# Transformer block with gated recurrence, latent attention, gated feed-forward and norms

A Trainium2 kernel in Tile, and a series of changes to it. Each change is traced through the code, then its result is given.

The kernel runs one block over 512 latent tokens and 256 context tokens of width 1024: modulated norm, a two-direction gated recurrence per head, latent attention, output projection, gated feed-forward and a final norm. `make_unit` streams each weight unit by DMA into one of three `wf` slots, ScalarE rounds it to an F32R high part, VectorE subtracts to get the low part, and `mm3` adds three TensorE products into PSUM. The recurrence and the attention features are Python generators in `side`, and `tick` weaves their instructions between the projection matmuls. PSUM holds two double-bank `big` slots and four `sm` slots; SBUF pools on the left and right are released and replaced as phases end. Dependencies between instructions come from the framework's record of tile accesses, which also places every semaphore.

## The inputs

The reference program's inputs, by name, type and shape:

~~~text
x: float32 [1, 512, 1024]
c: float32 [1, 1024]
ctx: float32 [1, 256, 1024]
c_ctx: float32 [1024]
w_mod: float32 [1, 1024, 6144]
b_mod: float32 [1, 6144]
g_norm_mix: float32 [1, 1024]
g_norm_ffn: float32 [1, 1024]
w_in: float32 [1, 1024, 3136]
g_q_norm: float32 [1, 256]
w_uq: float32 [1, 256, 768]
g_kv_norm: float32 [1, 256]
w_ukv: float32 [1, 256, 1024]
lb_fwd: float32 [2, 512]
lb_bwd: float32 [2, 512]
g_hgrn_norm: float32 [1, 128]
w_out: float32 [1, 1024, 1024]
w_gate: float32 [1, 1024, 2816]
w_up: float32 [1, 1024, 2816]
w_down: float32 [1, 2816, 1024]
g_final: float32 [1024]
~~~

## The kernel

This version passes the check below. Parts that the changes do not touch are left out, as marked.

~~~python
import math
from contextlib import ExitStack
import numpy as np
import concourse.bass as bass
import concourse.tile as tile
from concourse import mybir
from concourse._compat import with_exitstack
F32 = mybir.dt.float32
F32R = mybir.dt.float32r
I32 = mybir.dt.int32
BF16 = mybir.dt.bfloat16
AF = mybir.ActivationFunctionType
ALU = mybir.AluOpType
AX = mybir.AxisListType
P = 128
DM = 1024
KT = DM // P
NL = 512
NC = 256
NT = NL + NC
NH = 4
CH = 64
NCH = NL // CH
DFF = 2816
FT = DFF // P
EPS = 1e-6
SCALE = 1.0 / math.sqrt(192.0)
UNIT = 1024
NW_IN = 25
VC = {}
# ... lines 31 to 35 left out
NVEC = _off
CC = {}
# ... lines 38 to 41 left out
NCST = _off
@with_exitstack
def block_kernel(ctx: ExitStack, tc: tile.TileContext, xT, ctxT, vec, cin, cst, msk, wm, wmt, wi, wqkv, wo, wgu, wd, out):
    nc = tc.nc
    def pool(name, side, bufs=1):
        return tc.alloc_tile_pool(name=name, bufs=bufs, side=side, reuse_waits="tile")
    psum = ctx.enter_context(tc.tile_pool(name="psum", bufs=4, space=bass.MemoryType.PSUM))
    uid = [0]
    def nm(s):
        uid[0] += 1
        return f"{s}_{uid[0]}"
    def big():
        return psum.tile([P, 2, 512], F32, tag="big", name=nm("big"), bufs=2)
    def sm():
        return psum.tile([P, 512], F32, tag="sm", name=nm("sm"), bufs=4)
    class prio:
        def __init__(self, n):
            self.n = n
        def __enter__(self):
            self.p = tc.cur_priority
            tc.cur_priority = max(0, self.p - self.n)
        def __exit__(self, *a):
            tc.cur_priority = max(self.p, tc.cur_priority + self.n)
    L0 = pool("L0", "left")
    cs = L0.tile([P, NCST], F32, name="cs")
    vc = L0.tile([P, NVEC], F32, name="vc")
    ones = L0.tile([P, P], F32, name="ones")
    epst = L0.tile([P, 1], F32, name="epst")
# ... lines 70 to 72 left out
    epst2 = L0.tile([P, 1], F32, name="epst2")
    def V(name):
        a, b = VC[name]
        return vc[:, a:b]
    def C(name):
        a, b = CC[name]
        return cs[:, a:b]
    ident = C("ident")
    units = []
    for u in range(NW_IN):
        units.append(("wi", wi[u], UNIT))
    for u in range(4):
        units.append(("wqkv", wqkv[u], UNIT) if u != 1 else ("wqkv", wqkv[u][:, : UNIT // 2], UNIT // 2))
    for u in range(8):
        units.append(("wo", wo[u], UNIT))
    for u in range(2 * FT):
        units.append(("wgu", wgu[u], UNIT))
    for n in range(KT):
        for part in range(3):
            w = UNIT if part < 2 else DFF - 2 * UNIT
            units.append(("wd", wd[n][:, part * UNIT : part * UNIT + w], w))
    made = []
    stage = {"pool": L0, "f": 3, "s": 3}
    def make_unit(i):
        kind, src, w = units[i]
        f = L0.tile([P, UNIT], F32, tag="wf", name=nm("wf"), bufs=3)
        nc.sync.dma_start(f[:, :w], src)
        if kind == "wo" and i >= WO0 + 4:
            hi = stage["pool"].tile([P, UNIT], F32R, tag="rh", name=nm("rh"), bufs=4)
            lo = stage["pool"].tile([P, UNIT], F32R, tag="rl", name=nm("rl"), bufs=4)
        elif i == GU0 + 3:
            hi = N2.tile([P, UNIT], F32R, tag="xh", name=nm("xh"), bufs=1)
            lo = N2.tile([P, UNIT], F32R, tag="xl", name=nm("xl"), bufs=1)
        else:
            hi = L0.tile([P, UNIT], F32R, tag="wh", name=nm("wh"), bufs=3)
            lo = L0.tile([P, UNIT], F32R, tag="wl", name=nm("wl"), bufs=3)
        nc.scalar.copy(hi[:, :w], f[:, :w])
        nc.vector.tensor_sub(lo[:, :w], f[:, :w], hi[:, :w].bitcast(F32))
        made.append((hi, lo))
    WO0 = NW_IN + 4
    GU0 = WO0 + 8
    WD0 = GU0 + 2 * FT
    def prefetch(n):
        while len(made) < min(n, len(units)):
            make_unit(len(made))
    def unit(i, ahead=2):
        prefetch(i + 1 + ahead)
        return made[i]
    def mm3(o, L, R, start, stop):
        (lh, ll), (rh, rl) = L, R
        nc.tensor.matmul(o, lh, rh, start=start, stop=False, skip_group_check=True)
        nc.tensor.matmul(o, lh, rl, start=False, stop=False, skip_group_check=True)
        nc.tensor.matmul(o, ll, rh, start=False, stop=stop, skip_group_check=True)
    def sl(t, f):
        return f(t[0]), f(t[1])
    side = []
    def tick(n=1):
        for _ in range(n):
            for g in list(side[:3]):
                if next(g, 1):
                    side.remove(g)
    def drain():
        while side:
            tick()
    def rstd_sums(sqs, ntok):
        nb = ntok // P
        pss = sm()
        for b in range(nb):
            for j, s in enumerate(sqs):
                nc.tensor.matmul(pss[:, 2 * b : 2 * b + 2], s[:, b * P : (b + 1) * P], ones[:, 0:2],
                                 start=(j == 0), stop=(j == len(sqs) - 1), skip_group_check=True)
        return pss[:, 0 : 2 * nb : 2], nb
    def newton(r, t, v, n):
        for _ in range(n):
            nc.vector.tensor_mul(t, r, r)
            nc.vector.scalar_tensor_tensor(t, t, -0.5, v, op0=ALU.mult, op1=ALU.mult)
            nc.vector.scalar_tensor_tensor(r, t, 1.5, r, op0=ALU.add, op1=ALU.mult)
    def rstd_cols(tp, sums, dim, fast=False):
        src, n = sums
        v = tp.tile([P, 8], F32, tag="rs_v", name=nm("rsv"), bufs=2)[:, :n]
        t = tp.tile([P, 8], F32, tag="rs_t", name=nm("rst"), bufs=2)[:, :n]
        r = tp.tile([P, 8], F32, tag="rs_r", name=nm("rsr"), bufs=2)[:, :n]
# ... lines 155 to 159 left out
        else:
            i = tp.tile([P, 8], I32, tag="rs_i", name=nm("rsi"), bufs=2)[:, :n]
# ... lines 162 to 166 left out
    def rstd_diag(tp, cols):
        r, nb = cols
        dg = tp.tile([P, 4, P], F32, tag="rs_d", name=nm("rsd"), bufs=1)
        for b in range(nb):
            if b % 2:
                nc.scalar.activation(dg[:, b, :], ident, AF.Copy, scale=r[:, b : b + 1])
            else:
                nc.vector.tensor_scalar(dg[:, b, :], ident, r[:, b : b + 1], None, op0=ALU.mult)
        return dg, nb
    def rstd_spread(diag):
        dg, nb = diag
        pb = sm()
        for b in range(nb):
            nc.tensor.matmul(pb[:, b * P : (b + 1) * P], ones, dg[:, b, :], start=True, stop=True,
                             skip_group_check=True)
        return pb
    def rstd_bcast(tp, sqs, ntok, dim, fast=False):
        return rstd_spread(rstd_diag(tp, rstd_cols(tp, rstd_sums(sqs, ntok), dim, fast)))
    D = pool("D", "right")
    E = pool("E", "right")
    sp256 = E.tile([P, 3, NC], F32, tag="kr", name="sp256", bufs=1)
    spk = E.tile([P, NT], F32, tag="kl", name="spk", bufs=1)
    n256 = [0]
    n512 = [0]
    def temp(n):
        if n == NL:
            n512[0] += 1
            if n512[0] % 3 == 0:
                return spk[:, :NL]
            return A.tile([P, n], F32, tag="t512", name=nm("t512"), bufs=2)
        n256[0] += 1
        return sp256[:, n256[0] % 3, :]
    wsp = []
    for p, tag, n in ((E, "eb", 3), (E, "ea", 2), (D, "da", 2), (D, "db", 2), (D, "dc", 2)):
        t = p.tile([P, n, UNIT], F32, tag=tag, name=nm("wms"), bufs=1)
        wsp += [t[:, i, :] for i in range(n)]
    B = pool("B", "right")
    hh = B.tile([P, KT, NL], F32R, name="hh")
    hl = B.tile([P, KT, NL], F32R, name="hl")
    gh = B.tile([P, KT, NC], F32R, name="gh")
    gl = B.tile([P, KT, NC], F32R, name="gl")
    A = pool("A", "right")
    xs = A.tile([P, KT, NL], F32, name="xs")
    xc = A.tile([P, KT, NC], F32, name="xc")
    csil = A.tile([P, KT, 32], F32, name="csil")
    nc.gpsimd.memset(csil, 0.0)
    ce = A.tile([P, 16], F32, name="ce")
# ... lines 214 to 217 left out
    def load_wm(n):
        while len(wms) < n:
            u = len(wms)
            f = wsp[u] if u < len(wsp) else A.tile([P, UNIT], F32, tag="wm", name=nm("wm"), bufs=5)
            nc.sync.dma_start(f, wm[u])
            wms.append(f)
# ... lines 224 to 237 left out
    lb = L0.tile([P, 8], F32, name="lb")
    oml = L0.tile([P, 8], F32, name="oml")
    lm = A.tile([P, 8], F32, name="lm")
    l0 = A.tile([P, 8], F32, name="l0")
    l1 = A.tile([P, 8], F32, name="l1")
# ... lines 243 to 252 left out
    dummy = A.tile([P, 1], F32, name="dummy")
    nc.scalar.activation(dummy, epst, AF.Sqrt)
    acl = A.tile([P, NL], F32, name="acl")
    acc = A.tile([P, NC], F32, name="acc")
    def squares(src, acc_, n):
        for k in range(KT):
            sq_ = temp(n) if k else acc_
            nc.scalar.activation(sq_, src[:, k, :], AF.Square)
            if k:
                nc.vector.tensor_add(acc_, acc_, sq_)
    squares(xs, acl, NL)
    rl, rc = acl, acc
    def modvec(k):
        ps = sm()
        for j in range(2):
            f = wms[2 * k + j]
            for kk in range(4):
                g = kk
                nc.tensor.matmul(ps[32 * g : 32 * g + 32, :256], csil[:, 4 * j + kk, :], f[:, kk * 256 : (kk + 1) * 256],
                                 start=(j == 0), stop=(j == 1), skip_group_check=True, tile_position=(0, 32 * g))
        sb = A.tile([P, 256], F32, tag="modsb", name=nm("modsb"), bufs=1) if k % 2 else spk[:, NL:]
        nc.vector.tensor_copy(sb, ps[:, :256])
        return sb
    def modsel(k, sb):
        p2 = sm()
        for j in range(2):
            nc.tensor.matmul(p2[:, 2 * j : 2 * j + 2], sb[:, j * P : (j + 1) * P], C("sel"), start=True, stop=True,
                             skip_group_check=True)
        ab = A.tile([P, 4], F32, tag="ab", name=nm("ab"), bufs=KT)
        nc.vector.tensor_scalar(ab[:, 0:2], p2[:, 0:2], bm[:, 8 + k : 9 + k], 1.0, op0=ALU.add, op1=ALU.add)
        nc.vector.tensor_scalar(ab[:, 0:2], ab[:, 0:2], V("gmix")[:, k : k + 1], None, op0=ALU.mult)
        nc.vector.tensor_scalar(ab[:, 2:4], p2[:, 2:4], bm[:, k : k + 1], None, op0=ALU.add)
        return ab
    def make_h(src, r, n, k, ab, j, oh, ol):
        t = temp(n)
        nc.vector.scalar_tensor_tensor(t, src[:, k, :], ab[:, j : j + 1], r, op0=ALU.mult, op1=ALU.mult)
        nc.scalar.activation(oh[:, k, :], t, AF.Identity, bias=ab[:, 2 + j : 3 + j])
        nc.vector.scalar_tensor_tensor(ol[:, k, :], t, ab[:, 2 + j : 3 + j], oh[:, k, :].bitcast(F32), op0=ALU.add,
                                       op1=ALU.subtract)
    bm = V("bmod")
    Cv = pool("Cv", "left")
    vt = Cv.tile([P, 6, 512], F32, name="vt")
    pw = sm()
    def warm(n):
        for _ in range(n):
            nc.tensor.matmul(pw[:, :P], ones, ones, start=True, stop=True, skip_group_check=True)
# ... lines 299 to 309 left out
    def g0_mm(k, tts):
        w = unit(k // 2, 2)
        R = sl(w, lambda t: t[:, (k % 2) * 512 : (k % 2) * 512 + 512])
        for tt in tts:
            if tt < 4:
                L = (hh[:, k, tt * P : (tt + 1) * P], hl[:, k, tt * P : (tt + 1) * P])
            else:
                L = (gh[:, k, (tt - 4) * P : (tt - 3) * P], gl[:, k, (tt - 4) * P : (tt - 3) * P])
            mm3(vacc[tt], L, R, k == 0, k == KT - 1)
# ... lines 319 to 352 left out
    onh = D.tile([P, NH, NL], F32R, tag="da", name="onh", bufs=1)
    onl = D.tile([P, NH, NL], F32R, tag="db", name="onl", bufs=1)
    shg = D.tile([P, NH, NL], F32, tag="dc", name="shg", bufs=1)
    krh = E.tile([P, NT], F32R, tag="kr", name="krh", bufs=1)
    krl = E.tile([P, NT], F32R, tag="kl", name="krl", bufs=1)
    cq = E.tile([P, 2, 2, NL], F32R, tag="ea", name="cq", bufs=1)
    ck = E.tile([P, 2, 2, NT], F32R, tag="eb", name="ck", bufs=1)
    cqh, cql, ckh, ckl = cq[:, 0], cq[:, 1], ck[:, 0], ck[:, 1]
    mod = L0.tile([P, 4, 8], F32, name="mod")
    scx = cs[:, CC["cos"][0] : CC["cos"][0] + DM]
    def late_mod(i):
        sc = scx
        f = L0.tile([P, UNIT], F32, tag="wf", name=nm("wl"), bufs=3)
        nc.sync.dma_start(f, wmt[i])
        acc = mod[:, i // 8, i % 8 : i % 8 + 1]
        nc.vector.scalar_tensor_tensor(f, f, 1.0, sc, op0=ALU.mult, op1=ALU.mult, accum_out=acc)
        if i % 8 == 7:
            nc.vector.tensor_add(mod[:, i // 8, :], mod[:, i // 8, :], bm[:, 16 + i - 7 : 17 + i])
    HG = pool("HG", "left")
    scs = HG.tile([P, DM], F32, tag="U", name="scs", bufs=2)
    nc.sync.dma_start(scx, cin.rearrange("(o c) -> o c", o=1).to_broadcast([P, DM]))
    nc.scalar.activation(scs, scx, AF.Sigmoid)
    nc.vector.tensor_mul(scx, scx, scs)
    mk = HG.tile([P, 2, P], I32, name="mk")
    reset = HG.tile([P, 16, 33], BF16, name="reset")
    nc.gpsimd.memset(reset, 0.0)
    nc.gpsimd.memset(reset[:, :, 0:1], 1.0)
    nc.sync.dma_start(mk, msk)
    fc = HG.tile([P, NC + 2], F32, name="fc")
    nc.gpsimd.memset(fc, 1.0)
    am = []
    for j in range(2):
        t = HG.tile([P, 4, P], F32, name=f"am{j}")
        nc.gpsimd.memset(t, 0.0)
        am.append(t)
    zr = HG.tile([P, P], F32R, name="zr")
    nc.gpsimd.memset(zr.bitcast(F32), 0.0)
    zc = zr.bitcast(BF16)
    def project(u, lat=True, ctx_=True, ahead=2):
        w = unit(u, ahead)
        ps = big()
        for k in range(KT):
            L = sl(w, lambda t: t[:, k * P : (k + 1) * P])
            if lat:
                mm3(ps[:, 0, :], L, (hh[:, k, :], hl[:, k, :]), k == 0, k == KT - 1)
            if ctx_:
                mm3(ps[:, 1, :NC], L, (gh[:, k, :], gl[:, k, :]), k == 0, k == KT - 1)
            if k in ((1, 4) if ctx_ else (3,)):
                tick()
        return ps.rearrange("p a b -> p (a b)")
    HU = 8
    def gates(h, d):
        ps = project(HU + 3 * h + 1 + d + (4 if h else 0))
        sg = HG.tile([P, NT], F32, tag="sg", name=nm("sg"), bufs=2)
        nc.scalar.activation(sg, ps[:, :NT], AF.Sigmoid)
        kk = HG.tile([P, NT], F32, tag="kk", name=nm("kk"), bufs=3)
        nc.scalar.activation(kk, ps[:, :NT], AF.Sigmoid, scale=-1.0)
        return sg, kk
    def hgrn_q(h):
        ps = project(HU + 3 * h + (4 if h else 0), ctx_=False)
        q = HG.tile([P, NL], F32, tag="q", name=nm("q"), bufs=2)
        nc.scalar.copy(q, ps[:, :NL])
        return q
    dirs = {}
    done = {-1, ("s2", -1, 1)}
    def hgrn_dir(h, d, sk, qd):
        sg, kk = sk
        while ("s2", h - 1 + d, 1 - d) not in done:
            yield
        col = d * 4 + h
        lbs, oms = lb[:, col : col + 1], oml[:, col : col + 1]
        s3 = sg[:, :NL].rearrange("p (c t) -> p c t", t=CH)
        G = HG.tile([P, 2, NCH, 33], F32, tag="G", name=nm("G"), bufs=1)
        nc.scalar.activation(G[:, 0], s3[:, :, 32::-1], AF.Identity, scale=oms, bias=lbs)
        nc.scalar.activation(G[:, 1], s3[:, :, 31:64], AF.Identity, scale=oms, bias=lbs)
        nc.scalar.activation(fc[:, 1 : NC + 1], sg[:, NL:NT], AF.Identity, scale=oms, bias=lbs)
        S = HG.tile([P, 2, NCH, 33], F32, tag="S", name=nm("S"), bufs=1)
        nc.vector.tensor_tensor_scan(S.rearrange("p a c t -> p (a c t)"), G.rearrange("p a c t -> p (a c t)"),
                                     reset.rearrange("p a t -> p (a t)"), 1.0, op0=ALU.mult, op1=ALU.max)
        W = HG.tile([P, NC], F32, tag="W", name=nm("W"), bufs=1)
# ... lines 433 to 438 left out
        I = G
# ... lines 440 to 445 left out
        qt = HG.tile([P, NCH, CH], F32, tag="qt", name=nm("qt"), bufs=2)
        q3 = q.rearrange("p (c t) -> p c t", t=CH)
        k3 = kk[:, :NL].rearrange("p (c t) -> p c t", t=CH)
        if d == 0:
            nc.vector.scalar_tensor_tensor(k3[:, :, 0:32], k3[:, :, 0:32], oms, S[:, 0, :, 31::-1], op0=ALU.mult, op1=ALU.mult)
# ... lines 451 to 460 left out
        er = HG.tile([P, 2, NCH], F32, tag="er", name=nm("er"), bufs=2)
        nc.scalar.copy(er[:, 0, :], elast)
        nc.vector.tensor_mul(er[:, 1, :], eref, elast)
        qg = HG.tile([P, NCH, CH], F32, tag="qg", name=nm("qg"), bufs=2)
        nc.vector.tensor_mul(qg, qt, eref.rearrange("p (c o) -> p c o", o=1).to_broadcast([P, NCH, CH]))
        done.add(("s2", h, d))
        qf = qt.rearrange("p c t -> p (c t)")
# ... lines 468 to 470 left out
        cT = HG.tile([P, 2, P], F32, tag="cT", name=nm("cT"), bufs=1)
        for j in range(2):
            nc.tensor.transpose(pt2[:, j * P : (j + 1) * P], kk[:, NL + j * P : NL + (j + 1) * P], ident)
        nc.scalar.copy(cT.rearrange("p j t -> p (j t)"), pt2[:, : 2 * P])
        pt = sm()
        kT = HG.tile([P, 4, P], F32, tag="kT", name=nm("kT"), bufs=1)
        for j in range(4):
            nc.tensor.transpose(pt[:, j * P : (j + 1) * P], kk[:, j * P : (j + 1) * P], ident)
        nc.scalar.copy(kT.rearrange("p j t -> p (j t)"), pt)
        if h == NH - 1:
            yield
        pa = sm()
        nc.tensor.matmul(pa, zr, hh[:, 0, :], start=True, stop=False, skip_group_check=True)
        for j in range(4):
            for g in range(4):
                t0, n = (0, 64) if (g % 2) == d else (32 * (1 - d), 32)
                t0 += j * P + (g // 2) * CH
                s0 = j * P + g * 32
                nc.tensor.matmul(pa[32 * g : 32 * g + 32, t0 : t0 + n], kk[:, s0 : s0 + 32], qf[:, t0 : t0 + n],
                                 start=False, stop=True, skip_group_check=True, tile_position=(0, 32 * g))
        with prio(100):
            p4 = pa.rearrange("p (j t) -> p j t", t=P)
            nc.vector.copy_predicated(am[d], mk[:, d : d + 1, :].to_broadcast([P, 4, P]), p4)
        yield
        order = list(range(NCH)) if d == 0 else list(range(NCH - 1, -1, -1))
        vh = vt[:, :, h * P : (h + 1) * P]
        kv = [sm(), sm()]
        for j in range(2):
            nc.tensor.matmul(kv[1 - d][:, :P], cT[:, j, :], vh[:, 4 + j, :], start=(j == 0), stop=(j == 1),
                             skip_group_check=True)
        where = {0: kv[1 - d][:, :P]}
        cnt = [0, 0]
        cnt[1 - d] = 1
        for i in range(NCH - 1):
# ... lines 505 to 507 left out
            cnt[par] += 1
            r0 = par * CH
            nc.tensor.matmul(t, kT[r0 : r0 + CH, c // 2, :], vh[r0 : r0 + CH, c // 2, :], start=True, stop=True, tile_position=(r0, 0),
                             skip_group_check=True)
            where[i + 1] = t
        with prio(-100):
            U = HG.tile([P, NCH, P], F32, tag="U", name=nm("U"), bufs=2)
            nc.scalar.copy(U[:, order[0], :], where[0])
            for i in range(1, NCH):
                c0, c1 = order[i - 1], order[i]
                nc.scalar.activation(U[:, c1, :], where[i], AF.Copy, scale=er[:, 0, c0 : c0 + 1])
                nc.vector.scalar_tensor_tensor(U[:, c1, :], U[:, c0, :], er[:, 1, c0 : c0 + 1], U[:, c1, :], op0=ALU.mult, op1=ALU.add)
        dirs[h, d] = (qg, U)
    def hgrn_out(h):
        while (h, 0) not in dirs or (h, 1) not in dirs or "hg" not in done:
            yield
        a2 = HG.tile([P, 4, P], F32, tag="a2", name=nm("a2"), bufs=1)
        nc.gpsimd.tensor_add(a2, am[0], am[1])
        for _ in range(3 if h % 2 else 1):
            yield
# ... lines 528 to 539 left out
        sq = HG.tile([P, P], F32, tag="st", name=nm("osq"), bufs=1)
        ss = HG.tile([P, 4], F32, tag="rs_s", name=nm("oss"), bufs=1)
# ... lines 542 to 544 left out
        w = HG.tile([P, 4, P], F32, tag="rs_d", name=nm("ow"), bufs=1)
# ... lines 546 to 575 left out
    def mla_pass():
        acc = [big(), big()]
        acc = [acc[0][:, 0, :], acc[0][:, 1, :], acc[1][:, 0, :], acc[1][:, 1, :], sm()[:, :256], sm()[:, :256]]
        ss = HG.tile([P, 12], F32, tag="mss", name="mss")
        X = [HG.tile([P, 2, 512], F32, tag="U", name=nm("mx"), bufs=2) for _ in range(2)]
        Xc = HG.tile([P, 2, 256], F32, tag="qt", name="mxc", bufs=2)
        junk = HG.tile([P, 256], F32, tag="W", name="mjunk", bufs=1)
        def norm(tts):
# ... lines 584 to 591 left out
            with prio(100):
                for i, tt in enumerate(tts):
                    if tt < 4:
                        for part in range(2):
                            p = slice(part * 256, part * 256 + 256)
                            nc.vector.tensor_scalar(X[tt // 2][:, tt % 2, p], acc[tt][:, p], rr[:, 2 * i + part : 2 * i + part + 1],
                                                    None, op0=ALU.mult)
                    else:
                        nc.vector.tensor_scalar(Xc[:, tt - 4, :], acc[tt], rr[:, i : i + 1], None, op0=ALU.mult)
        for u in range(4):
            w = unit(4 + u)
            for tt in range(6):
                for kk in range(2):
                    k = 2 * u + kk
                    if tt < 4:
                        L = (hh[:, k, tt * P : (tt + 1) * P], hl[:, k, tt * P : (tt + 1) * P])
                    else:
                        L = (gh[:, k, (tt - 4) * P : (tt - 3) * P], gl[:, k, (tt - 4) * P : (tt - 3) * P])
                    c0 = kk * 512 + (0 if tt < 4 else 256)
                    mm3(acc[tt], L, sl(w, lambda t: t[:, c0 : kk * 512 + 512]), k == 0, k == KT - 1)
                if u == 3 and tt % 2:
                    norm((tt - 1, tt))
            mods((6, 2, 0, 0)[u])
        return X, Xc
    def mla_feats(X, Xc):
        yield
        for j in range(4):
            o, g, i = (cq, V("gq"), j) if j < 2 else (ck, V("gkv"), j - 2)
            segs = [(0, 4, [X[t // 2][:, t % 2, j * P : (j + 1) * P] for t in range(4)])]
            if j >= 2:
                segs.append((NL, 2, [Xc[:, t, i * P : (i + 1) * P] for t in range(2)]))
            for a, n, src in segs:
                ps = sm()
                for t in range(n):
                    nc.tensor.transpose(ps[:, t * P : (t + 1) * P], src[t], ident)
                w = n * P
                gc = g[:, i : i + 1]
                nc.scalar.activation(o[:, 0, i, a : a + w], ps[:, :w], AF.Copy, scale=gc)
                nc.vector.scalar_tensor_tensor(o[:, 1, i, a : a + w], ps[:, :w], gc, o[:, 0, i, a : a + w].bitcast(F32),
                                               op0=ALU.mult, op1=ALU.subtract)
            yield
    SWAP = [i ^ 16 for i in range(32)]
    SWAP = [i ^ 16 for i in range(32)]
    def mla_kpe():
        ps = project(KPU)
        kp = HG.tile([P, NL], F32, tag="q", name=nm("kp"), bufs=2)
        m = HG.tile([P, NL], F32, tag="sg", name=nm("kpm"), bufs=2)
        nc.vector.tensor_mul(kp[0:64, :], ps[0:64, :NL], C("cos")[0:64, :])
        nc.vector.tensor_mul(kp[64:128, :], ps[64:128, :NL], C("sin")[64:128, :])
        nc.scalar.copy(m[0:64, :], kp[64:128, :])
        nc.vector.tensor_add(kp[0:64, :], kp[0:64, :], m[0:64, :])
        for src, c in ((ps[0:64, NL:NT], slice(NL, NT)), (kp[0:64, :], slice(0, NL))):
            for r in (slice(0, 64), slice(64, 128)):
                nc.scalar.copy(krh[r, c], src)
                nc.vector.tensor_sub(krl[r, c], src, krh[0:64, c].bitcast(F32))
    KPU = HU + 16
    nm_ = [0]
    lim_ = [12]
    def mods(n):
        for _ in range(n):
            if nm_[0] < lim_[0]:
                late_mod(nm_[0])
                nm_[0] += 1
    side.append(mla_feats(*mla_pass()))
    qd = {}
    for h in range(NH):
        qd[h] = hgrn_q(h)
        tick()
        s0 = gates(h, 0)
        side.append(hgrn_dir(h, 0, s0, qd))
        tick()
        s1 = gates(h, 1)
        side += [hgrn_dir(h, 1, s1, qd), hgrn_out(h)]
        tick()
        if h == 0:
            hg_pass()
            mods(12 - nm_[0])
            nc.sync.dma_start(cs[:, CC["cos"][0] :], cst[:, CC["cos"][0] :])
    mla_kpe()
    tick()
    B.release()
    F1 = pool("F1", "right")
    qnh = F1.tile([P, NH, NL], F32R, name="qnh")
    qnl = F1.tile([P, NH, NL], F32R, name="qnl")
    qs = F1.tile([P, NH, NL], F32R, name="qs")
    vh = F1.tile([P, 6, 512], F32R, name="vh")
    vl = F1.tile([P, 6, 512], F32R, name="vl")
    QU = NW_IN
    wv = unit(QU)
    half = lambda w, k: (w[0][:, k * 512 : k * 512 + 512], w[1][:, k * 512 : k * 512 + 512])
    def make_k(h):
        for a, w in ((0, NL), (NL, NC)):
            ps = sm()[:, :w]
            for k in range(2):
                L = sl(half(wk, k), lambda t: t[:, h * P : (h + 1) * P])
                mm3(ps, L, (ckh[:, k, a : a + w], ckl[:, k, a : a + w]), k == 0, k == 1)
            nc.scalar.copy(knh[:, h, a : a + w], ps)
            nc.vector.tensor_sub(knl[:, h, a : a + w], ps, knh[:, h, a : a + w].bitcast(F32))
    def make_q(h):
        ps = big()[:, 0, :]
        for k in range(2):
            L = sl(half(wq_n, k), lambda t: t[:, h * P : (h + 1) * P])
            mm3(ps, L, (cqh[:, k, :], cql[:, k, :]), k == 0, k == 1)
        nc.scalar.activation(qnh[:, h, :], ps, AF.Copy, scale=SCALE)
        nc.vector.scalar_tensor_tensor(qnl[:, h, :], ps, SCALE, qnh[:, h, :].bitcast(F32), op0=ALU.mult,
                                       op1=ALU.subtract)
    def make_qr(p):
# ... lines 699 to 702 left out
        m1 = HG.tile([P, NL], F32, tag="q", name=nm("m1"), bufs=2)
        m2 = HG.tile([P, NL], F32, tag="sg", name=nm("m2"), bufs=2)
        with prio(-100):
# ... lines 706 to 709 left out
            for j in range(2):
                h = 2 * p + j
                a, b = (slice(0, 64), slice(64, 128)) if j == 0 else (slice(64, 128), slice(0, 64))
                nc.scalar.copy(qs[a, h, :], m1[a, :])
                nc.vector.tensor_sub(qs[b, h, :], m1[a, :], qs[a, h, :].bitcast(F32))
    def make_v(t2):
        ps = big()
        for i in range(2):
            tt = 2 * t2 + i
            for k in range(2):
                mm3(ps[:, i, :], (ckh[:, k, tt * P : (tt + 1) * P], ckl[:, k, tt * P : (tt + 1) * P]), half(wv, k),
                    k == 0, k == 1)
            nc.scalar.copy(vh[:, tt, :], ps[:, i, :])
            nc.vector.tensor_sub(vl[:, tt, :], ps[:, i, :], vh[:, tt, :].bitcast(F32))
    for t2 in range(3):
        make_v(t2)
        tick()
    wq_r = unit(QU + 1)
    for p in range(2):
        make_qr(p)
        tick()
    nc.sync.dma_start(scx, cin.rearrange("(o c) -> o c", o=1).to_broadcast([P, DM]))
    scs = HG.tile([P, DM], F32, tag="U", name="scs", bufs=2)
    nc.scalar.activation(scs, scx, AF.Sigmoid)
    nc.vector.tensor_mul(scx, scx, scs)
    lim_[0] = 32
    wq_n = unit(QU + 2, 1)
    nc.scalar.activation(epst2, scs[:, 0:1], AF.Exp)
    for h in range(NH):
        make_q(h)
        tick()
    drain()
    HG.release()
    Cv.release()
    F2 = pool("F2", "left")
    knh = F2.tile([P, NH, NT], F32R, name="knh")
    knl = F2.tile([P, NH, NT], F32R, name="knl")
    G_ = pool("G", "left")
    wk = unit(QU + 3, 0)
    make_k(0)
    def wout_mm(ps, n, ks, a, w):
        u = unit(WO0 + n, 2)
        for k in ks:
            L = sl(u, lambda t: t[:, k * P : (k + 1) * P])
            R = (omh[:, k, a : a + w], oml_[:, k, a : a + w]) if k < 4 else (onh[:, k - 4, a : a + w], onl[:, k - 4, a : a + w])
            mm3(ps[:, :w], L, R, k == 4, k == 3)
    def wout_a(n):
        ps = sm()
        wout_mm(ps, n, range(4, 8), 0, NL)
        return ps
    def scores(h, t):
        ps = big()
        qsl = slice(t * P, (t + 1) * P)
        a = slice(0, 64) if h % 2 == 0 else slice(64, 128)
        passes = [(qnh[:, h, qsl], knh[:, h, :]), (qnh[:, h, qsl], knl[:, h, :]), (qnl[:, h, qsl], knh[:, h, :]),
                  (qs[:, h, qsl], krh), (qs[a, h, qsl], krl[a, :])]
        for i, (L, R) in enumerate(passes):
            nc.tensor.matmul(ps[:, 0, :], L, R[:, :NL], start=(i == 0), stop=(i == 4), skip_group_check=True)
            nc.tensor.matmul(ps[:, 1, :NC], L, R[:, NL:], start=(i == 0), stop=(i == 4), skip_group_check=True)
        f = ps.rearrange("p a b -> p (a b)")[:, :NT]
        st = G_.tile([P, 4], F32, tag="ast", name=nm("ast"), bufs=4)
        nc.vector.tensor_reduce(st[:, 0:1], f, AX.X, ALU.max, negate=True)
        p = G_.tile([P, NT], F32, tag="pp", name=nm("pp"), bufs=3)
        nc.scalar.activation(p, f, AF.Exp, bias=st[:, 0:1], accum_out=st[:, 1:2])
        nc.vector.reciprocal(st[:, 2:3], st[:, 1:2])
        if t % 2 == 0:
            nc.scalar.activation(p, p, AF.Copy, scale=st[:, 2:3])
        else:
            nc.vector.tensor_scalar(p, p, st[:, 2:3], None, op0=ALU.mult)
        return p
    def transp(h, t, p, pth, ptl):
        qsl = slice(t * P, (t + 1) * P)
        for a, n in ((0, 4), (4, 2)):
            ps = sm()
            for j in range(n):
                nc.tensor.transpose(ps[:, j * P : (j + 1) * P], p[:, (a + j) * P : (a + j + 1) * P], ident)
            f = ps[:, : n * P].rearrange("p (j t) -> p j t", t=P)
            nc.scalar.copy(pth[:, a : a + n, qsl], f)
            nc.vector.tensor_sub(ptl[:, a : a + n, qsl], f, pth[:, a : a + n, qsl].bitcast(F32))
    def pv(h, pth, ptl):
        ps = sm()
        for j in range(6):
            c = slice(h * P, (h + 1) * P)
            mm3(ps, (vh[:, j, c], vl[:, j, c]), (pth[:, j, :], ptl[:, j, :]), j == 0, j == 5)
        nc.scalar.copy(omh[:, h, :], ps)
        nc.vector.tensor_sub(oml_[:, h, :], ps, omh[:, h, :].bitcast(F32))
    seq = [(h, t) for h in range(NH) for t in range(4)]
# ... lines 797 to 799 left out
    for i in range(len(seq)):
        if i + 2 < len(seq):
            ps_of.append(scores(*seq[i + 2]))
        if i < NH - 1:
            make_k(i + 1)
        if i == NH - 1:
            omh = E.tile([P, NH, NL], F32R, tag="ea", name="omh", bufs=1)
            oml_ = E.tile([P, NH, NL], F32R, tag="eb", name="oml", bufs=1)
# ... lines 808 to 811 left out
        if t == 0:
            pt_of[h] = (G_.tile([P, 6, NL], F32R, tag="pth", name=nm("pth"), bufs=1),
                        G_.tile([P, 6, NL], F32R, tag="ptl", name=nm("ptl"), bufs=1))
# ... lines 815 to 825 left out
    x1 = X1.tile([P, KT, NL], F32, name="x1")
    H2 = pool("H2", "left")
    h2h = H2.tile([P, KT, NL], F32R, name="h2h")
    h2l = H2.tile([P, KT, NL], F32R, name="h2l")
# ... lines 830 to 834 left out
    def add_sq(key, src, n):
        if n == 0:
            t = N2.tile([P, 256], F32, tag=f"sqa{key}", name=nm("sqa"), bufs=1)
            sqa[key] = [t]
            nc.scalar.activation(t, src, AF.Square)
        else:
            t = N2.tile([P, 256], F32, tag="sqt", name=nm("sqt"), bufs=4)
            nc.scalar.activation(t, src, AF.Square)
            if n < KT - 1:
                nc.vector.tensor_add(sqa[key][0], sqa[key][0], t)
            else:
                sqa[key].append(t)
    def wout(n, a, w):
        if n < len(wps):
            ps = wps[n]
        else:
            ps = sm()
            wout_mm(ps, n, range(4, 8), a, w)
        wout_mm(ps, n, range(0, 4), a, w)
        nc.vector.scalar_tensor_tensor(x1[:, n, a : a + w], ps[:, :w], mod[:, 0, n : n + 1], x1[:, n, a : a + w],
                                       op0=ALU.mult, op1=ALU.add)
        for b in range(a, a + w, 256):
            add_sq(b, x1[:, n, b : b + 256], n)
    def norm2(a):
# ... lines 859 to 862 left out
        for n in range(KT):
            t = N2.tile([P, 256], F32, tag="n2", name=nm("n2"), bufs=2)
# ... lines 865 to 875 left out
    msc = L0.tile([P, 8], F32, name="msc")
# ... lines 877 to 888 left out
    FF = pool("FF", "left")
    ah = FF.tile([P, FT, NL], F32R, name="ah")
    al = FF.tile([P, FT, NL], F32R, name="al")
    def gu_mm(ps, j, u, a, w):
        for k in range(KT):
            L = sl(u, lambda t: t[:, k * P : (k + 1) * P])
            mm3(ps[:, j, a : a + w], L, (h2h[:, k, a : a + w], h2l[:, k, a : a + w]), k == 0, k == KT - 1)
    def gu_act(n, ps):
        sg = FF.tile([P, NL], F32, tag="sgl", name=nm("sgl"), bufs=2)
        nc.scalar.activation(sg, ps[:, 0, :], AF.Silu)
        nc.vector.tensor_mul(sg, sg, ps[:, 1, :])
        nc.scalar.copy(ah[:, n, :], sg)
        nc.vector.tensor_sub(al[:, n, :], sg, ah[:, n, :].bitcast(F32))
# ... lines 902 to 919 left out
    def ffn_down(n, a, w):
        us = [unit(WD0 + 3 * n + j, 2 - j) for j in range(3)]
        ps = sm()
        for k in range(FT):
            L = sl(us[k // 8], lambda t: t[:, (k % 8) * P : (k % 8 + 1) * P])
            mm3(ps[:, :w], L, (ah[:, k, a : a + w], al[:, k, a : a + w]), k == 0, k == FT - 1)
            if k in (3, 9):
                tick()
        nc.vector.scalar_tensor_tensor(x1[:, n, a : a + w], ps[:, :w], mod[:, 3, n : n + 1], x1[:, n, a : a + w],
                                       op0=ALU.mult, op1=ALU.add)
        for b in range(a, a + w, 256):
            add_sq(b, x1[:, n, b : b + 256], n)
    nc.scalar.activation(epst2, epst, AF.Sqrt)
    def final(a):
        w = 256
        dg = rstd_diag(N2, rstd_cols(N2, rstd_sums(sqa[a], w), DM, fast=True))
        yield
        pb = rstd_spread(dg)
        for n in range(KT):
            nc.vector.scalar_tensor_tensor(x1[:, n, a : a + w], x1[:, n, a : a + w], V("gfin")[:, n : n + 1],
                                           pb[:, :w], op0=ALU.mult, op1=ALU.mult)
            if n % 2:
                e = nc.sync if n % 4 == 1 else nc.scalar
                e.dma_start(out[a // 256, :, n - 1 : n + 1, :], x1[:, n - 1 : n + 1, a : a + w])
# ... lines 944 to 955 left out
def _shape_constants():
# ... lines 957 to 978 left out
    return c, m
def _tiles(w):
    k, n = w.shape
    return w.reshape(k // P, P, n // P, P).transpose(2, 1, 0, 3).reshape(n // P, P, k)
def kernel(**inputs):
    import concourse.bacc as bacc
    from concourse.bass_utils import run_bass_kernel_spmd
    f = {k: np.asarray(v) for k, v in inputs.items()}
    ct = np.ascontiguousarray
    w_in, w_mod = f["w_in"][0], f["w_mod"][0]
    kt = lambda w: w.reshape(KT, P, -1).transpose(1, 0, 2)
    col = lambda v: v.reshape(-1, P).T
    arr = {}
    arr["xT"] = ct(kt(f["x"][0].T))
    arr["ctxT"] = ct(kt(f["ctx"][0].T))
    arr["vec"] = ct(np.concatenate([
        col(f["c"][0]), col(f["c_ctx"]), col(f["b_mod"][0]), col(f["g_norm_mix"][0]), col(f["g_norm_ffn"][0]),
        col(f["g_q_norm"][0]), col(f["g_kv_norm"][0]),
        col(f["lb_fwd"][0]), col(f["lb_bwd"][0]), col(f["lb_fwd"][1]), col(f["lb_bwd"][1]),
        col(f["g_hgrn_norm"][0]), col(f["g_final"])], axis=1))
    arr["cin"] = ct(f["c"][0])
    arr["cst"], arr["msk"] = _shape_constants()
    mods = kt(w_mod)
    wm = []
    for k in range(KT):
        g = np.concatenate([mods[:, :, DM + k * P : DM + (k + 1) * P], mods[:, :, k * P : (k + 1) * P]], axis=2)
        wm += [g[:, 0:4].reshape(P, UNIT), g[:, 4:8].reshape(P, UNIT)]
    arr["wm"] = ct(np.stack(wm))
    arr["wmt"] = ct(w_mod[:, 2 * DM :].T.reshape(32, P, DM))
    names = ("cq", "ckv", "kpe", "hq", "hi", "hg", "ff", "fb")
    sizes = (256, 256, 64, 512, 512, 512, 512, 512)
    offs = np.cumsum((0,) + sizes)
    part = {n: w_in[:, offs[i] : offs[i + 1]] for i, n in enumerate(names)}
    hi, hg, cc = kt(part["hi"]), kt(part["hg"]), kt(np.concatenate([part["cq"], part["ckv"]], axis=1))
    wi = [w[:, 2 * j : 2 * j + 2].reshape(P, UNIT) for w in (hi, cc) for j in range(4)]
    tl = {n: _tiles(part[n]) for n in ("hq", "ff", "fb")}
    for h in range(NH):
        wi += [tl["hq"][h], tl["ff"][h], tl["fb"][h]]
        if h == 0:
            wi += [hg[:, 2 * j : 2 * j + 2].reshape(P, UNIT) for j in range(4)]
    swap = np.arange(64) ^ 16
    kp = part["kpe"]
    wi += [_tiles(np.concatenate([kp, kp[:, swap]], axis=1))[0]]
    arr["wi"] = ct(np.stack(wi))
    wq = f["w_uq"][0].reshape(2, P, NH, 192).transpose(1, 0, 2, 3)
    wkv = f["w_ukv"][0].reshape(2, P, NH, 256).transpose(1, 0, 2, 3)
    rr = np.zeros((P, UNIT), np.float32)
    rr[:, : UNIT // 2] = wq[..., 128:].reshape(P, UNIT // 2)
    arr["wqkv"] = ct(np.stack([wkv[..., 128:].reshape(P, UNIT), rr, wq[..., :128].reshape(P, UNIT),
                               wkv[..., :128].reshape(P, UNIT)]))
    arr["wo"] = ct(_tiles(f["w_out"][0]))
    wg, wu = _tiles(f["w_gate"][0]), _tiles(f["w_up"][0])
    arr["wgu"] = ct(np.stack([wg, wu], axis=1).reshape(2 * FT, P, UNIT))
    arr["wd"] = ct(_tiles(f["w_down"][0]))
    nc = bacc.Bacc("TRN2", target_bir_lowering=False, num_devices=1)
    args, feed = [], {}
    for name, a in arr.items():
        feed[f"in_{name}_dram"] = a
        args.append(nc.dram_tensor(f"in_{name}_dram", a.shape, mybir.dt.from_np(a.dtype), kind="ExternalInput").ap())
    args.append(nc.dram_tensor("out_0_dram", (2, P, KT, 256), F32, kind="ExternalOutput").ap())
# ... lines 1039 to 1041 left out
    o = r.results[0]["out_0_dram"]
    return ct(o.transpose(0, 3, 2, 1).reshape(1, NL, DM))
~~~

## The check

Each version is built for the chip and then run in the instruction-level simulator with its race detector on. The run must end, and the outputs must be finite and agree with the reference within bounds. A version can fail by a data race (a PSUM bank conflict among them), a semaphore race, a deadlock, NaN or inf, wrong values, a read of memory that it has not written, or a refusal by the build. The simulator fills memory that was never written with NaN and refuses most reads of bytes that still belong to an earlier tile. Tile gives a tile its slot at its first write; tiles of one tag take their slots in the order in which the code first writes them, while other ready work may be reordered; a deadlock over slots is found when the kernel is built.

## Change 1, to the kernel above

~~~diff
--- before.py
+++ after.py
@@ -631,19 +631,28 @@
                                                op0=ALU.mult, op1=ALU.subtract)
             yield
     SWAP = [i ^ 16 for i in range(32)]
-    SWAP = [i ^ 16 for i in range(32)]
     def mla_kpe():
-        ps = project(KPU)
-        kp = HG.tile([P, NL], F32, tag="q", name=nm("kp"), bufs=2)
-        m = HG.tile([P, NL], F32, tag="sg", name=nm("kpm"), bufs=2)
-        nc.vector.tensor_mul(kp[0:64, :], ps[0:64, :NL], C("cos")[0:64, :])
-        nc.vector.tensor_mul(kp[64:128, :], ps[64:128, :NL], C("sin")[64:128, :])
-        nc.scalar.copy(m[0:64, :], kp[64:128, :])
-        nc.vector.tensor_add(kp[0:64, :], kp[0:64, :], m[0:64, :])
-        for src, c in ((ps[0:64, NL:NT], slice(NL, NT)), (kp[0:64, :], slice(0, NL))):
-            for r in (slice(0, 64), slice(64, 128)):
-                nc.scalar.copy(krh[r, c], src)
-                nc.vector.tensor_sub(krl[r, c], src, krh[0:64, c].bitcast(F32))
+        w, _ = unit(KPU)
+        ps = big()
+        for k in range(KT):
+            for i in range(2):
+                for o, n, t in ((ps[:, 0, :], NL, (hh, hl)), (ps[:, 1, :NC], NC, (gh, gl))):
+                    nc.tensor.matmul(o, w[:, k * P : (k + 1) * P], t[i][:, k, :n], start=(k == 0 and i == 0),
+                                     stop=(k == KT - 1 and i == 1), skip_group_check=True)
+            if k in (1, 4):
+                tick()
+        ps = ps.rearrange("p a b -> p (a b)")
+        kp = HG.tile([P, NT], F32, tag="kk", name=nm("kp"), bufs=3)
+        m = HG.tile([P, NT], F32, tag="sg", name=nm("kpm"), bufs=2)
+        nc.scalar.copy(m[0:64, :], ps[64:128, :NT])
+        nc.vector.tensor_add(kp[0:64, :], ps[0:64, :NT], m[0:64, :])
+        nc.vector.stream_shuffle(m[0:64, :NL], kp[0:64, :NL], SWAP)
+        nc.vector.tensor_mul(kp[0:64, :NL], kp[0:64, :NL], C("cos")[0:64, :])
+        nc.vector.tensor_mul(m[0:64, :NL], m[0:64, :NL], C("sin")[0:64, :])
+        nc.vector.tensor_add(kp[0:64, :NL], kp[0:64, :NL], m[0:64, :NL])
+        for r in (slice(0, 64), slice(64, 128)):
+            nc.scalar.copy(krh[r, :], kp[0:64, :])
+            nc.vector.tensor_sub(krl[r, :], kp[0:64, :], krh[0:64, :].bitcast(F32))
     KPU = HU + 16
     nm_ = [0]
     lim_ = [12]
~~~

The change rewrites `mla_kpe` to use only the first tile of `unit(KPU)` against both halves of the activations, add the two row halves of `ps`, and form the rotary partner with `stream_shuffle`. Two things are to be checked: whether columns 64 to 127 of each block of `w` hold the low parts of columns 0 to 63, and whether `SWAP` produces the partner rows that `C("sin")` expects.

`KPU` is `HU + 16`, which is 24, and `units` lists it as kind `wi` with width `UNIT`. `make_unit` therefore puts rounded weights in all 1,024 columns of `hi` and the remainders in `lo`. The host builds this unit as `_tiles(np.concatenate([kp, kp[:, swap]], axis=1))[0]`, and `_tiles` lays column c of row block k at `k * 128 + c`. In every block, columns 0 to 63 are high parts of `kp`, and columns 64 to 127 are high parts of `kp` permuted by `np.arange(64) ^ 16`. The low parts sit in the tile that `w, _ = unit(KPU)` drops.

With y the projection, rows 64 to 127 of `ps` hold y[r ^ 16], so the `tensor_add` leaves y[r] + y[r ^ 16] in `kp[0:64, :]`.

`SWAP` pairs lane i with i ^ 16, the host's own permutation. The sum is unchanged by that exchange, so the shuffle hands `kp` back as its own partner. Columns 512 to 767 are not rotated and carry the same sum. `krh` and `krl` hold wrong rotary keys, and every score takes its rotary term from them.

Verdict: it gives wrong values.

Result: the version gave wrong values.

~~~text
output 0 (1, 512, 1024): relative error 3.850e-01 (under 2e-2 is asked for); farthest at (0, 249, 816): 0.5690722465515137 for -4.012814044952393
~~~

## Change 2, to the kernel above

~~~diff
--- before.py
+++ after.py
@@ -487,10 +487,12 @@
                 t0 += j * P + (g // 2) * CH
                 s0 = j * P + g * 32
                 nc.tensor.matmul(pa[32 * g : 32 * g + 32, t0 : t0 + n], kk[:, s0 : s0 + 32], qf[:, t0 : t0 + n],
-                                 start=False, stop=True, skip_group_check=True, tile_position=(0, 32 * g))
+                                 start=True, stop=True, skip_group_check=True, tile_position=(0, 32 * g))
         with prio(100):
             p4 = pa.rearrange("p (j t) -> p j t", t=P)
-            nc.vector.copy_predicated(am[d], mk[:, d : d + 1, :].to_broadcast([P, 4, P]), p4)
+            for g in range(2):
+                r = slice(g * CH, (g + 1) * CH)
+                nc.vector.copy_predicated(am[d][r, :, r], mk[r, d : d + 1, r].to_broadcast([CH, 4, CH]), p4[r, :, r])
         yield
         order = list(range(NCH)) if d == 0 else list(range(NCH - 1, -1, -1))
         vh = vt[:, :, h * P : (h + 1) * P]
~~~

The change sets `start=True` on the score matmuls that follow the zeroing matmul on `pa`, and limits `copy_predicated` to the two diagonal blocks. Two things are to be checked: whether the columns of `pa` outside the 32-wide matmuls still hold readable zeros when copied, and whether the two blocks cover every position of `am[d]` that `mk` selects.

The zeroing matmul multiplies `zr`, 128 by 128 zeros, with `hh[:, 0, :]`, so it writes 0 to all 128 rows and 512 columns of `pa`. Each score matmul then writes 32 rows and 64 or 32 columns. The Trainium skill's "PSUM — Partial Sum Buffer" page states that a starting matmul clears the written bits of its bank and quadrant but not the data, overwrites only the elements it names, and that the rest stays readable. No two score matmuls share an element, so nothing has to accumulate. The skipped 32 columns keep 0, and the named ones get the product itself where they used to get the product added to 0.

Rows of group g are scored only at columns `j * P + (g // 2) * CH` plus 0 to 63, which are the two 64 by 64 diagonal blocks of each j. Outside them the full-size copy could only move the 0 from `pa`. `nc.gpsimd.memset(t, 0.0)` has already put 0 in `am[d]` there. Whatever `mk` selects outside the blocks, `am[d]` ends with the same contents.

Verdict: it passes the check.

Result: the version passed the check.

## Change 3, to the kernel above

~~~diff
--- before.py
+++ after.py
@@ -744,6 +744,11 @@
     F2 = pool("F2", "left")
     knh = F2.tile([P, NH, NT], F32R, name="knh")
     knl = F2.tile([P, NH, NT], F32R, name="knl")
+    krl1 = F2.tile([P, NT], F32R, name="krl1")
+    nc.gpsimd.tensor_copy(krl1[64:128, :], krl[64:128, :])
+    nc.gpsimd.memset(krl1[0:64, :].bitcast(F32), 0.0)
+    nc.gpsimd.memset(krl[64:128, :].bitcast(F32), 0.0)
+    krl = [krl, krl1]
     G_ = pool("G", "left")
     wk = unit(QU + 3, 0)
     make_k(0)
@@ -760,9 +765,8 @@
     def scores(h, t):
         ps = big()
         qsl = slice(t * P, (t + 1) * P)
-        a = slice(0, 64) if h % 2 == 0 else slice(64, 128)
         passes = [(qnh[:, h, qsl], knh[:, h, :]), (qnh[:, h, qsl], knl[:, h, :]), (qnl[:, h, qsl], knh[:, h, :]),
-                  (qs[:, h, qsl], krh), (qs[a, h, qsl], krl[a, :])]
+                  (qs[:, h, qsl], krh), (qs[:, h, qsl], krl[h % 2])]
         for i, (L, R) in enumerate(passes):
             nc.tensor.matmul(ps[:, 0, :], L, R[:, :NL], start=(i == 0), stop=(i == 4), skip_group_check=True)
             nc.tensor.matmul(ps[:, 1, :NC], L, R[:, NL:], start=(i == 0), stop=(i == 4), skip_group_check=True)
~~~

The change replaces the half-height last pass of `scores` with a full-height one, using `krl` and a new tile `krl1`, each with one half of its rows zeroed. Two things are to be checked: whether `krl1` takes rows 64 to 127 of `krl` before the memset clears them, and whether `krl[h % 2]` keeps the rows that face the high part of `qs` for each head.

`mla_kpe()` has written both halves of `krl` over all 768 columns before `F2` is opened, and the name is rebound to a list only after that call. The copy of `krl[64:128, :]` and the memset of the same rows are both GpSimd instructions, in that order, and the framework tracks the write after the read. The Trainium skill's "GPSIMD Engine Reference" page gives core k partitions 16k to 16k+15 of every instruction, so the same cores do both for the same rows, the copy first. The copy writes an F32R output, and the memsets go through `.bitcast(F32)`, the form already used for `zr`, which an F32R matmul reads.

In `make_qr`, `h = 2 * p + j`, so an even head has its high part in rows 0 to 63 of `qs` and an odd head in rows 64 to 127. `krl[0]` keeps rows 0 to 63 and `krl[1]` keeps rows 64 to 127. The other 64 rows multiply finite low parts of `qs` by 0. The full-height pass adds exactly the half-height product.

Verdict: it passes the check.

Result: the version passed the check.

## Change 4, on top of change 3

~~~diff
--- before.py
+++ after.py
@@ -80,7 +80,7 @@
     ident = C("ident")
     units = []
     for u in range(NW_IN):
-        units.append(("wi", wi[u], UNIT))
+        units.append(("wi", wi[u], UNIT) if u < NW_IN - 1 else ("kp", wi[u][:, : UNIT // 2], UNIT // 2))
     for u in range(4):
         units.append(("wqkv", wqkv[u], UNIT) if u != 1 else ("wqkv", wqkv[u][:, : UNIT // 2], UNIT // 2))
     for u in range(8):
@@ -106,8 +106,14 @@
         else:
             hi = L0.tile([P, UNIT], F32R, tag="wh", name=nm("wh"), bufs=3)
             lo = L0.tile([P, UNIT], F32R, tag="wl", name=nm("wl"), bufs=3)
-        nc.scalar.copy(hi[:, :w], f[:, :w])
-        nc.vector.tensor_sub(lo[:, :w], f[:, :w], hi[:, :w].bitcast(F32))
+        if kind == "kp":
+            f3 = f[:, :w].rearrange("p (k c) -> p k c", c=64)
+            h3 = hi.rearrange("p (k s c) -> p k s c", s=2, c=64)
+            nc.scalar.copy(h3[:, :, 0], f3)
+            nc.vector.tensor_sub(h3[:, :, 1], f3, h3[:, :, 0].bitcast(F32))
+        else:
+            nc.scalar.copy(hi[:, :w], f[:, :w])
+            nc.vector.tensor_sub(lo[:, :w], f[:, :w], hi[:, :w].bitcast(F32))
         made.append((hi, lo))
     WO0 = NW_IN + 4
     GU0 = WO0 + 8
@@ -385,8 +391,8 @@
         t = HG.tile([P, 4, P], F32, name=f"am{j}")
         nc.gpsimd.memset(t, 0.0)
         am.append(t)
-    zr = HG.tile([P, P], F32R, name="zr")
-    nc.gpsimd.memset(zr.bitcast(F32), 0.0)
+    zr = HG.tile([P, P], F32, name="zr")
+    nc.gpsimd.memset(zr, 0.0)
     zc = zr.bitcast(BF16)
     def project(u, lat=True, ctx_=True, ahead=2):
         w = unit(u, ahead)
@@ -480,17 +486,23 @@
         if h == NH - 1:
             yield
         pa = sm()
-        nc.tensor.matmul(pa, zr, hh[:, 0, :], start=True, stop=False, skip_group_check=True)
+        for g in (1 - d, 3 - d):
+            c0 = (g // 2) * CH + 32 * d
+            nc.tensor.matmul(pa[32 * g : 32 * g + 32].rearrange("p (j t) -> p j t", t=P)[:, :, c0 : c0 + 32],
+                             zc[:, 0:32], zc[:, 0:P].rearrange("p (j t) -> p j t", t=32), start=True, stop=True,
+                             skip_group_check=True, tile_position=(0, 32 * g))
         for j in range(4):
             for g in range(4):
                 t0, n = (0, 64) if (g % 2) == d else (32 * (1 - d), 32)
                 t0 += j * P + (g // 2) * CH
                 s0 = j * P + g * 32
                 nc.tensor.matmul(pa[32 * g : 32 * g + 32, t0 : t0 + n], kk[:, s0 : s0 + 32], qf[:, t0 : t0 + n],
-                                 start=False, stop=True, skip_group_check=True, tile_position=(0, 32 * g))
+                                 start=True, stop=True, skip_group_check=True, tile_position=(0, 32 * g))
         with prio(100):
             p4 = pa.rearrange("p (j t) -> p j t", t=P)
-            nc.vector.copy_predicated(am[d], mk[:, d : d + 1, :].to_broadcast([P, 4, P]), p4)
+            for g in range(2):
+                r = slice(g * CH, (g + 1) * CH)
+                nc.vector.copy_predicated(am[d][r, :, r], mk[r, d : d + 1, r].to_broadcast([CH, 4, CH]), p4[r, :, r])
         yield
         order = list(range(NCH)) if d == 0 else list(range(NCH - 1, -1, -1))
         vh = vt[:, :, h * P : (h + 1) * P]
@@ -631,19 +643,28 @@
                                                op0=ALU.mult, op1=ALU.subtract)
             yield
     SWAP = [i ^ 16 for i in range(32)]
-    SWAP = [i ^ 16 for i in range(32)]
     def mla_kpe():
-        ps = project(KPU)
-        kp = HG.tile([P, NL], F32, tag="q", name=nm("kp"), bufs=2)
-        m = HG.tile([P, NL], F32, tag="sg", name=nm("kpm"), bufs=2)
-        nc.vector.tensor_mul(kp[0:64, :], ps[0:64, :NL], C("cos")[0:64, :])
-        nc.vector.tensor_mul(kp[64:128, :], ps[64:128, :NL], C("sin")[64:128, :])
-        nc.scalar.copy(m[0:64, :], kp[64:128, :])
-        nc.vector.tensor_add(kp[0:64, :], kp[0:64, :], m[0:64, :])
-        for src, c in ((ps[0:64, NL:NT], slice(NL, NT)), (kp[0:64, :], slice(0, NL))):
-            for r in (slice(0, 64), slice(64, 128)):
-                nc.scalar.copy(krh[r, c], src)
-                nc.vector.tensor_sub(krl[r, c], src, krh[0:64, c].bitcast(F32))
+        w, _ = unit(KPU)
+        ps = big()
+        for k in range(KT):
+            for i in range(2):
+                for o, n, t in ((ps[:, 0, :], NL, (hh, hl)), (ps[:, 1, :NC], NC, (gh, gl))):
+                    nc.tensor.matmul(o, w[:, k * P : (k + 1) * P], t[i][:, k, :n], start=(k == 0 and i == 0),
+                                     stop=(k == KT - 1 and i == 1), skip_group_check=True)
+            if k in (1, 4):
+                tick()
+        ps = ps.rearrange("p a b -> p (a b)")
+        kp = HG.tile([P, NT], F32, tag="kk", name=nm("kp"), bufs=3)
+        m = HG.tile([P, NT], F32, tag="sg", name=nm("kpm"), bufs=2)
+        nc.scalar.copy(m[0:64, :], ps[64:128, :NT])
+        nc.vector.tensor_add(kp[0:64, :], ps[0:64, :NT], m[0:64, :])
+        nc.vector.stream_shuffle(m[0:64, :NL], kp[0:64, :NL], SWAP)
+        nc.vector.tensor_mul(kp[0:64, :NL], kp[0:64, :NL], C("cos")[0:64, :])
+        nc.vector.tensor_mul(m[0:64, :NL], m[0:64, :NL], C("sin")[0:64, :])
+        nc.vector.tensor_add(kp[0:64, :NL], kp[0:64, :NL], m[0:64, :NL])
+        for r in (slice(0, 64), slice(64, 128)):
+            nc.scalar.copy(krh[r, :], kp[0:64, :])
+            nc.vector.tensor_sub(krl[r, :], kp[0:64, :], krh[0:64, :].bitcast(F32))
     KPU = HU + 16
     nm_ = [0]
     lim_ = [12]
@@ -1020,9 +1041,8 @@
         wi += [tl["hq"][h], tl["ff"][h], tl["fb"][h]]
         if h == 0:
             wi += [hg[:, 2 * j : 2 * j + 2].reshape(P, UNIT) for j in range(4)]
-    swap = np.arange(64) ^ 16
-    kp = part["kpe"]
-    wi += [_tiles(np.concatenate([kp, kp[:, swap]], axis=1))[0]]
+    wi += [np.zeros((P, UNIT), np.float32)]
+    wi[-1][:, : UNIT // 2] = kt(part["kpe"]).reshape(P, UNIT // 2)
     arr["wi"] = ct(np.stack(wi))
     wq = f["w_uq"][0].reshape(2, P, NH, 192).transpose(1, 0, 2, 3)
     wkv = f["w_ukv"][0].reshape(2, P, NH, 256).transpose(1, 0, 2, 3)
~~~

The change packs the high and low parts of the `kpe` weights into one tile, rewrites `mla_kpe` for it, and zeroes only the skipped blocks of `pa` with bf16 matmuls. Two things are to be checked: whether the layout written through `h3` matches the blocks of `w` that `mla_kpe` reads, and whether the zero and score matmuls together write every element of `pa` that is copied.

The host stores `kt(part["kpe"])` so that row block k, column c lands at `k * 64 + c`, in 512 columns. `f3` reads them as 8 by 64, and `h3` views the 1,024 columns of `hi` as 8 by 2 by 64. Block k of `hi` then holds high parts at 0 to 63 and low parts at 64 to 127, and all 1,024 columns are written. `mla_kpe` reads `w[:, k * P : (k + 1) * P]` against both `t[0]` and `t[1]`. Rows 0 to 63 of `ps` are high products, rows 64 to 127 low products of the same columns, and their sum is the projection. Since that sum is the projection itself, the shuffle by `SWAP` gives row r its partner r ^ 16, which the host's permuted columns gave before. `lo` is neither written nor read, so it takes no slot.

For d = 0 the zero matmuls take g = 1 and 3 at chunk columns 0 to 31, where scores start at 32. For d = 1 they take g = 0 and 2 at 32 to 63, where scores stop at 32. The other groups score all 64 columns. The Trainium skill's "PSUM — Partial Sum Buffer" page says a start clears bits and leaves data, so both 64 by 64 blocks of all four j are complete when copied.

Verdict: it passes the check.

Result: the version passed the check.

## Change 5, on top of change 4

~~~diff
--- before.py
+++ after.py
@@ -106,14 +106,8 @@
         else:
             hi = L0.tile([P, UNIT], F32R, tag="wh", name=nm("wh"), bufs=3)
             lo = L0.tile([P, UNIT], F32R, tag="wl", name=nm("wl"), bufs=3)
-        if kind == "kp":
-            f3 = f[:, :w].rearrange("p (k c) -> p k c", c=64)
-            h3 = hi.rearrange("p (k s c) -> p k s c", s=2, c=64)
-            nc.scalar.copy(h3[:, :, 0], f3)
-            nc.vector.tensor_sub(h3[:, :, 1], f3, h3[:, :, 0].bitcast(F32))
-        else:
-            nc.scalar.copy(hi[:, :w], f[:, :w])
-            nc.vector.tensor_sub(lo[:, :w], f[:, :w], hi[:, :w].bitcast(F32))
+        nc.scalar.copy(hi[:, :w], f[:, :w])
+        nc.vector.tensor_sub(lo[:, :w], f[:, :w], hi[:, :w].bitcast(F32))
         made.append((hi, lo))
     WO0 = NW_IN + 4
     GU0 = WO0 + 8
~~~

The change removes the `kp` branch from `make_unit`, so that unit is split into `hi` and `lo` over its first `w` columns like the others. Two things are to be checked: whether every column of `hi` that `mla_kpe` reads has been written, and whether each 128-column block of it holds the high and low parts of the same 64 weight columns.

In the version it starts from, `units` lists unit 24 as `("kp", wi[u][:, : UNIT // 2], UNIT // 2)`, so w is 512. `nc.scalar.copy(hi[:, :w], f[:, :w])` now fills columns 0 to 511 of `hi` and nothing else. `mla_kpe` reads `w[:, k * P : (k + 1) * P]` for k from 0 to 7, which is 1,024 columns. Reads at k = 0 to 3 stay inside the written half; k = 4 asks for columns 512 to 639. Tag `wh` has three slots, and the 24 units before this one were each written 1,024 columns wide. The upper half of the slot therefore still holds an earlier unit's weights, and the read at k = 4 is of bytes that belong to that tile.

The written half is wrong too. Block k, for k below 4, now holds high parts of row blocks 2k and 2k + 1 side by side, and the low parts go to the dropped `lo`. That would show only when the output is compared, whereas the read of the stale half stops the run inside `mla_kpe`. A chip would multiply by the stale weights.

Verdict: it reads memory that it has not written, or goes out of bounds.

Result: the version read memory that it had not written, or went out of bounds.

~~~text
RuntimeError: Attempt to read data for sbuf tensor wh_290_2086 (id: 267) accessed memory that's potentially conflicting with
  - wh_241_1758 (line 107, id: 229)
~~~
